# A change to a kernel

A Trainium2 kernel in Tile for eight cores. Each change is traced through the code before it is run; then its result is given, and at the end why.

## The inputs

From the reference program:

~~~python
D_MODEL = 2048
BATCH = 1
SEQ = 128
DEPTH = 1
DEC_BATCH = 1
DEC_SEQ = 512
PAST_LEN = 256
GRID_W = 64
N_HEADS_A = 8
HEAD_K = 128
HEAD_V = 128
WIDTH_A = N_HEADS_A * HEAD_V
N_GROUPS_B = 8
GROUP_C = 128
WIDTH_B = N_GROUPS_B * GROUP_C
MIX_WIDTH = WIDTH_A + WIDTH_B
SGU_CHUNK = 128
DELTA_CHUNK = 64
SHORT_CONV = 5
FFN_CONV = 3
D_FF = 5632
N_MOD = 6
EPS = 1e-6
QK_WIDTH = N_HEADS_A * HEAD_K
QKV_WIDTH = 2 * QK_WIDTH + WIDTH_A
IN_OFFSETS = (QKV_WIDTH, QKV_WIDTH + WIDTH_A, QKV_WIDTH + WIDTH_A + 2 * N_HEADS_A,
              QKV_WIDTH + WIDTH_A + 4 * N_HEADS_A, QKV_WIDTH + WIDTH_A + 4 * N_HEADS_A + WIDTH_B)
P_IN = QKV_WIDTH + WIDTH_A + 4 * N_HEADS_A + 2 * WIDTH_B
kernel_name = "hybrid_gdn_gmlp_flow_step"
_first_inputs = setup_float32
_narrow_inputs = setup_float32
~~~

The reference program's inputs, by name, type and shape, before any split over the cores:

~~~text
x_prompt: bfloat16 [1, 128, 2048]
x_sample: bfloat16 [1, 512, 2048]
state_fwd: bfloat16 [1, 1, 8, 128, 128]
state_bwd: bfloat16 [1, 1, 8, 128, 128]
c: bfloat16 [1, 2048]
c_ctx: bfloat16 [2048]
w_ada: bfloat16 [1, 2048, 12288]
b_ada: bfloat16 [1, 12288]
norm1_w: bfloat16 [1, 2048]
w_in: bfloat16 [1, 2048, 6176]
conv_a_w: bfloat16 [1, 1, 5, 3072]
a_log: bfloat16 [1, 2, 8]
dt_bias: bfloat16 [1, 2, 8]
gdn_norm_w: bfloat16 [1, 128]
sgu_norm_w: bfloat16 [1, 1024]
sgu_w: bfloat16 [1, 8, 128, 128]
sgu_b: bfloat16 [1, 8, 128]
w_out: bfloat16 [1, 2048, 2048]
norm2_w: bfloat16 [1, 2048]
w_up: bfloat16 [1, 2048, 11264]
ffn_conv_w: bfloat16 [1, 3, 3, 11264]
ffn_conv_b: bfloat16 [1, 11264]
w_down: bfloat16 [1, 5632, 2048]
final_norm_w: bfloat16 [2048]
~~~

## The kernel

This version passes the check below. Parts that the changes do not touch are left out, as marked.

~~~python
from collections import deque
import ml_dtypes
import numpy as np
import concourse.bass as bass
from concourse import mybir
F32 = mybir.dt.float32
BF = mybir.dt.bfloat16
A = mybir.AluOpType
AF = mybir.ActivationFunctionType
AX = mybir.AxisListType.X
SP = {mybir.EngineType.SP}
ALLC = ("core_a", "core_b", "hbm")
GROUPS = [list(range(8))]
D = 2048
KT = 16
EPS = 1e-6
FF = 704
LEVELS = (1, 2, 4, 8, 16, 32, 64)
def input_shard_spec():
    return {
        "c": (None, ALLC),
        "c_ctx": (ALLC,),
# ... lines 23 to 60 left out
def kernel(tc, ins, outs):
    nc = tc.nc
    te, ve, se, po, sy = nc.tensor, nc.vector, nc.scalar, nc.gpsimd, nc.sync
    def exchange(out, src, stream=None, **pat):
        with tc.collective(replica_groups=GROUPS, shared_outs=[out], sems=1, stream=stream) as cc:
            (recv,) = cc.sems
            inc = cc.remote_dma_broadcast_einops(out, src, remote_sem=recv, **pat)
            cc.wait_inc(recv, inc, acquire=[out])
    def gather(out, src, pattern="R p f -> S p R f", stream=None):
        exchange(out, src, stream, repeat=pattern)
    def alltoall(out, src, pattern="R p S f -> S p R f", stream=None):
        exchange(out, src, stream, rearrange=pattern)
    pid = nc.partition_id()
# ... lines 74 to 82 left out
    def at(kb, shape, dt, name, bufs=1):
        return bg.tile(shape, dt, name=name, offset=int(kb * 1024), bufs=bufs)
    def bank(tag="f", dt=F32):
        return psp.tile([128, 512 if dt == F32 else 1024], dt, name="ps_" + tag, tag=tag)
    ca = per.tile([128, 256], BF, name="ca")
    sy.dma_start(out=ca[:], in_=ca_d[:, :])
    ident, ones = ca[:, 0:128], ca[:, 128:256]
    stA, stB, stC, stD = (per.tile([128, 128], BF, name="st" + n) for n in "ABCD")
    for st_ in (stB, stA, stD, stC):
        ve.memset(st_[:], 0.0)
    def rows(ap):
        return ap.rearrange("(a p) -> a p", p=128)
# ... lines 95 to 105 left out
    wab = per.tile([128, KT, 32], BF, name="wab")
    NCB = 256 + 512 + 7 * 128
    cb = per.tile([128, NCB], BF, name="cb")
# ... lines 109 to 111 left out
    adb = per.tile([128, 2, 2], BF, name="adb")
    wq = at(20, [128, 3, KT, 128], BF, "wq")
    wt = at(36, [128, 2, KT, 128], BF, "wt")
    wu = at(32, [128, KT, 128], BF, "wu")
    st0 = per.tile([128, 2, 128], BF, name="st0")
    sguw = per.tile([128, 128], BF, name="sguw")
    sgub = per.tile([1, 128], BF, name="sgub")
    snw = per.tile([128, 128], BF, name="snw")
    xo = per.tile([128, 5, 256], BF, name="xo")
    ada2 = [at(56 + 8 * q, [128, 2, 2048], BF, f"ada2_{q}") for q in range(4)]
    wo = at(100, [128, KT, 256], BF, "wo")
    def load_x(i):
        sy.dma_start(out=xt[i][:], in_=ins["x_prompt"][0] if i == 0 else ins["x_sample"][0, (i - 1) * 128 : i * 128, :])
    def load_w(dst, col):
        sy.dma_start(out=dst, in_=w_in[:, :, bass.ds(col + pid * 128, 128)])
    mhalf = per.tile([128, 1], F32, name="mhalf")
    po.memset(mhalf[:], -0.5)
    epst = per.tile([128, 1], F32, name="epst")
    po.memset(epst[:], EPS)
    def rsqrt(out, src):
        return po.tensor_tensor(out, src, mhalf[0 : out.shape[0], :].to_broadcast([out.shape[0], out.shape[-1]]), op=A.pow)
    def rsqrt_act(out, src, scale):
        return se.activation(out, src, AF.Abs_reciprocal_sqrt, scale=scale, bias=epst[0 : out.shape[0], :])
# ... lines 135 to 142 left out
    csil = per.tile([128, 2, 2], BF, name="csil")
# ... lines 144 to 146 left out
    colA = per.tile([128, 128], F32, name="colA")
    mods = per.tile([128, 96, 2], F32, name="mods")
    def ada_mm(wtile, lo, n, pm):
        for t in range(n):
            for k in range(2):
                te.matmul(
                    pm[:, (lo + t) * 2 : (lo + t) * 2 + 2],
                    lhsT=wtile[:, k, t * 128 : (t + 1) * 128],
                    rhs=csil[:, k, :],
                    start=k == 0,
                    stop=k == 1,
                )
    def mod_sum(lo, n, rec):
        o = mods[:, lo : lo + n].rearrange("p t v -> p (t v)")
        ve.tensor_reduce(o, rec.rearrange("p r f -> p f r"), axis=AX, op=A.add)
        ve.tensor_tensor(
            mods[:, lo : lo + n],
            mods[:, lo : lo + n],
            colA[:, lo : lo + n].unsqueeze(2).to_broadcast([128, n, 2]),
            op=A.add,
        )
    ssx = per.tile([128, 6], F32, name="ssx")
    rsx = per.tile([128, 6], F32, name="rsx")
    hT = at(0, [128, KT, 640], BF, "hT")
    hflat = hT[:].rearrange("p k t -> p (k t)")
    def ss_act(i, a, b, c):
        se.activation(hflat[:, i * D + a : i * D + b], xt[i][:, a:b], AF.Square, accum_out=ssx[:, c : c + 1])
    def ss_dve(i, a, b, c):
        ve.scalar_tensor_tensor(
            hflat[:, i * D + a : i * D + b], xt[i][:, a:b], 1.0, xt[i][:, a:b], A.mult, A.mult, accum_out=ssx[:, c : c + 1]
        )
    def rstd_x(i):
        ve.tensor_scalar(rsx[:, i : i + 1], ssx[:, i : i + 1], 1.0 / D, EPS, A.mult, A.add)
        rsqrt(rsx[:, i : i + 1], rsx[:, i : i + 1])
    def scale_x(i):
        ve.tensor_scalar(xt[i][:], xt[i][:], rsx[:, i : i + 1], None, A.mult)
    first = per.tile([1, 1], BF, name="first")
    first_f = per.tile([1, 1], F32, name="first_f")
    a1 = per.tile([128, 16, 2], F32, name="a1")
# ... lines 186 to 272 left out
    CH = (0, 1, 4, 2, 3)
    GR = ((0, 1), (1, 3), (3, 5))
# ... lines 275 to 278 left out
    ZT = []
    for g, (lo, hi) in enumerate(GR):
# ... lines 281 to 285 left out
        for m in LEVELS:
            w_ = 2 * n * (128 + m)
            zz.append(zall[:, o : o + w_].rearrange("p (q f) -> p q f", q=2 * n))
            o += w_
        ZT.append(zz)
    XX = at(47.5, [128, 5, 2, 256], BF, "XX")
    po.tensor_copy(
        XX[:].rearrange("p c d (s f) -> p (c d s) f", s=2), ident.unsqueeze(1).to_broadcast([128, 20, 128])
    )
    def small(name, dt=F32, shape=(128, 5, 2)):
        return per.tile(list(shape), dt, name=name)
    zm = per.tile([128, 7, 2, 128], BF, name="zm")
    wabs = per.tile([128, KT, 4], BF, name="wabs")
    abt = per.tile([128, 5, 4], F32, name="abt")
    spt, sneg, srel, glog, beta, ebe, lnb = (
        small(n) for n in ("spt", "sneg", "srel", "glog", "beta", "ebe", "lnb")
    )
    ealog = small("ealog", shape=(128, 2))
    ghl = small("ghl", BF, (128, 2, 5, 2))
    gc, ngc, kdx, egl, egc, beg = (small(n) for n in ("gc", "ngc", "kdx", "egl", "egc", "beg"))
    E = per.tile([128, 5, 4, 128], BF, name="E")
    colB = per.tile([128, 16], F32, name="colB")
    gnw = per.tile([128, 1], F32, name="gnw")
    dconv = at(139.875, [128, 15, 128], BF, "dconv")
    kq = at(146.5, [128, 5, 256], BF, "kq")
    kn = at(128, [128, 5, 128], BF, "kn")
    qn = at(129.25, [128, 5, 128], BF, "qn")
    vb = at(130.5, [128, 5, 2, 128], BF, "vb")
    kbg = at(133, [128, 5, 2, 128], BF, "kbg")
    kqT = at(52.5, [128, 5, 256], BF, "kqT")
    vv = at(151.5, [128, 5, 128], BF, "vv")
    ssq, rqk = small("ssq"), small("rqk")
    ja = per.tile([128, 128], BF, name="ja")
    jk = per.tile([128, 128], BF, name="jk")
    colC = per.tile([128, 110], F32, name="colC")
    i32 = per.tile([128, 32], BF, name="i32")
    m2 = per.tile([128, 128], F32, name="m2")
    mo = per.tile([128, 4, 2, 2], F32, name="mo")
    a2 = per.tile([128, 2, 2], F32, name="a2")
    sg = per.tile([128, 5, 128], BF, name="sg")
    gsv = at(149, [128, 5, 128], BF, "gsv")
    uT = at(150.25, [128, 640], BF, "uT")
    sst = per.tile([128, 5], F32, name="sst")
    rsv = per.tile([128, 5], F32, name="rsv")
    ssr = per.tile([128, 8, 5], F32, name="ssr")
    swT = per.tile([128, 128], BF, name="swT")
    obT = per.tile([128, 640], BF, name="obT")
    svn = at(152.75, [128, 5, 128], BF, "svn")
    idf = per.tile([128, 128], F32, name="idf")
    sso = per.tile([128, 5], F32, name="sso")
    rso = per.tile([128, 5], F32, name="rso")
    oaS = [per.tile([128, n], BF, name=f"oaS{q}") for q, n in enumerate((128, 256, 256))]
    og = per.tile([128, 5, 128], BF, name="og")
    Sb = per.tile([128, 2, 4, 128], BF, name="Sb")
    sto = per.tile([128, 2, 128], BF, name="sto")
    xoT = at(42.25, [128, 2, 640], BF, "xoT")
    nth = [0]
    def scratch():
        nth[0] += 1
        return at(44 + nth[0] % 3, [128, 256], F32, f"th{nth[0]}")
    def silu2(dst, src, n):
        for a in range(0, n, 256):
            b = min(n, a + 256)
            th = scratch()
            se.activation(th[:, 0 : b - a], src[:, a:b], AF.Tanh, scale=0.5)
            ve.scalar_tensor_tensor(dst[:, a:b], th[:, 0 : b - a], 1.0, src[:, a:b], A.add, A.mult)
    fills = deque()
    def fill(n):
        while n > 0 and fills:
            fills.popleft()()
            n -= 1
    def fill_project(w, evac_s, evac_p):
        box = {}
        def sample(k):
            if k == 0:
                box["s"] = bank("f")
            for kk in (k, k + 1):
                te.matmul(
                    box["s"][:], lhsT=w[:, kk, :], rhs=hT[:, kk, 128:640], start=kk == 0, stop=kk == KT - 1
                )
            if k == KT - 2:
                evac_s(box["s"][:])
        def prompt(k):
            if k == 0:
                box["p"] = bank("f")
            for kk in range(k, k + 8):
                te.matmul(
                    box["p"][:, 0:128], lhsT=w[:, kk, :], rhs=hT[:, kk, 0:128], start=kk == 0, stop=kk == KT - 1
                )
            if k == KT - 8:
                evac_p(box["p"][:, 0:128])
        fills.extend([lambda k=k: sample(k) for k in range(0, KT, 2)])
        fills.extend([lambda k=k: prompt(k) for k in range(0, KT, 8)])
    def fill_tokmajor(w, evac):
        box = {}
        def piece(i, k):
            if k == 0 and i in (1, 0):
                box[i == 0] = bank("f")
            p = box[i == 0]
            o = p[:, 0:128] if i == 0 else p[:, (i - 1) * 128 : i * 128]
            for kk in range(k, k + 8):
                te.matmul(
                    o, lhsT=hT[:, kk, i * 128 : (i + 1) * 128], rhs=w[:, kk, :], start=kk == 0, stop=kk == KT - 1
                )
            if k == 8 and i == 4:
                evac(slice(1, 5), p[:])
            if k == 8 and i == 0:
                evac(slice(0, 1), p[:, 0:128])
        fills.extend([lambda i=i, k=k: piece(i, k) for i in (1, 2, 3, 4, 0) for k in (0, 8)])
    def conv_in(j):
        fill_project(
            wq[:, j],
            lambda p: se.copy(xpad[:, j, 134:646], p),
            lambda p: ve.tensor_copy(xpad[:, j, 2:130], p),
        )
    def conv5(dst, i, j):
        off = 0 if i == 0 else 132 + (i - 1) * 128
        for s in range(5):
            te.matmul(
                dst, lhsT=xpad[:, j, off + s : off + s + 128], rhs=dconv[:, j * 5 + s, :], start=s == 0, stop=s == 4
            )
    def cols(ap, m, par):
        return ap.rearrange("p (b t m) -> p b t m", t=2, m=m)[:, :, par, :]
    def cols2(ap, m, par):
        return ap.rearrange("p d (b t m) -> p d b t m", t=2, m=m)[:, :, :, par, :]
    def compact(ap, m):
        return ap.rearrange("p d (b m) -> p d b m", m=m)
    def ATt(i, d):
        return E[:, i, 2 * d, :]
    def XT(i, d):
        return XX[:, CH.index(i), d, (1 - d) * 128 : (1 - d) * 128 + 128]
    ET = mybir.EngineType
    ordered = tc.manual_schedule(engines={ET.PE, ET.DVE, ET.Activation, ET.Pool})
# ... lines 419 to 423 left out
    conv_in(1)
    fill(99)
    pab = bank("g")
    for i in range(5):
        for k in range(KT):
            te.matmul(
                pab[:, i * 4 : i * 4 + 4],
                lhsT=hT[:, k, i * 128 : (i + 1) * 128],
                rhs=wabs[:, k, :],
                start=k == 0,
                stop=k == KT - 1,
            )
    pB2 = bank("g", BF)
    te.transpose(pB2[:, 0:128], stD[:], ident)
    ve.tensor_copy(abt[:].rearrange("p c q -> p (c q)"), pab[:, 0:20])
    ve.tensor_tensor(spt[:], abt[:, :, 0:2], adb[:, 1, :].unsqueeze(1).to_broadcast([128, 5, 2]), op=A.add)
    ve.tensor_scalar(srel[:], spt[:], 0.0, None, A.max)
    ve.scalar_tensor_tensor(sneg[:], srel[:], -2.0, spt[:], A.mult, A.add)
    se.activation(ealog[:], adb[:, 0, :], AF.Exp)
    se.activation(ebe[:], abt[:, :, 2:4], AF.Exp, scale=-1.0)
    se.activation(sneg[:], sneg[:], AF.Exp)
    ve.tensor_scalar(ebe[:], ebe[:], 1.0, None, A.add)
    ve.reciprocal(beta[:], ebe[:])
    se.activation(sneg[:], sneg[:], AF.Ln, bias=1.0)
    se.activation(lnb[:], ebe[:], AF.Ln)
    ve.tensor_copy(colB[:], pB2[:, 0:16])
    ve.tensor_tensor(spt[:], srel[:], sneg[:], op=A.add)
    ve.scalar_tensor_tensor(glog[:], spt[:], -1.0, ealog[:].unsqueeze(1).to_broadcast([128, 5, 2]), A.mult, A.mult)
    ve.tensor_copy(ghl[:, 0], glog[:])
# ... lines 453 to 460 left out
    conv_in(0)
    fill(99)
    pg = bank("g")
    for d in range(2):
# ... lines 465 to 471 left out
    ve.tensor_tensor(
        kdx[:].rearrange("p c d -> p (c d)"), pg[:, 10:20], gc[:].rearrange("p c d -> p (c d)"), op=A.subtract
    )
    se.activation(egl[:].rearrange("p c d -> p (c d)"), pg[:, 10:20], AF.Exp)
    se.activation(egc[:], gc[:], AF.Exp)
    se.activation(kdx[:], kdx[:], AF.Exp)
    ve.tensor_tensor(beg[:], beta[:], egc[:], op=A.mult)
    ve.tensor_scalar(beta[:], beta[:], 0.5, None, A.mult)
    def conv_kq(c):
        i = CH[c]
        pc = bank("g")
        conv5(pc[:, 0:128], i, 0)
        conv5(pc[:, 128:256], i, 1)
        silu2(kq[:, i, :], pc, 256)
    def decays(c):
        i = CH[c]
        pE = bank("f")
        te.matmul(pE[:], lhsT=ident, rhs=negm, start=True, stop=False)
        for d in range(2):
            for h in range(2):
                te.matmul(
                    pE[:, d * 256 : d * 256 + 256],
                    lhsT=ghl[:, h, i, d : d + 1].to_broadcast([128, 128]),
                    rhs=cum[:, d, :].unsqueeze(1).to_broadcast([128, 2, 128]),
                    start=False,
                    stop=h == 1 and d == 1,
                )
        for d in range(2):
            se.activation(E[:, i, 2 * d, :], pE[:, d * 256 : d * 256 + 128], AF.Exp, bias=ngc[:, i, d : d + 1])
            se.activation(
                E[:, i, 2 * d + 1, :],
                pE[:, d * 256 + 128 : d * 256 + 256],
                AF.Exp,
                bias=lnb[:, i, d : d + 1],
                scale=-1.0,
            )
    def norm_a(g):
        lo, hi = GR[g]
        for c in range(lo, hi):
            i = CH[c]
            se.activation(ja[:], kq[:, i, 0:128], AF.Square, accum_out=ssq[:, c, 0:1])
            ve.scalar_tensor_tensor(
                jk[:], kq[:, i, 128:256], 1.0, kq[:, i, 128:256], A.mult, A.mult, accum_out=ssq[:, c, 1:2]
            )
        rg = rqk[:, lo:hi].rearrange("p c a -> p (c a)")
        ve.tensor_scalar(rg, ssq[:, lo:hi].rearrange("p c a -> p (c a)"), 4.0 * EPS, None, A.add)
        return rsqrt(rg, rg)
    def norm_b(g):
        for c in range(*GR[g]):
            i = CH[c]
            ve.tensor_scalar(kn[:, i, :], kq[:, i, 128:256], rqk[:, c, 1:2], None, A.mult)
            ve.tensor_scalar(qn[:, i, :], kq[:, i, 0:128], rqk[:, c, 0:1], 128.0**-0.5, A.mult, A.mult)
            pT = bank("g", BF)
            te.transpose(pT[:, 0:128], qn[:, i, :], ident)
            te.transpose(pT[:, 128:256], kn[:, i, :], ident)
            se.copy(kqT[:, i, :], pT[:, 0:256])
    def norm_c(g):
        for c in range(*GR[g]):
            i = CH[c]
            pG = bank("g")
            te.matmul(pG[:, 0:256], lhsT=kqT[:, i, 128:256], rhs=kqT[:, i, :], start=True, stop=True)
            Ei = E[:, i].rearrange("p (d f) t -> p d (f t)", f=2)
            ve.tensor_tensor(Ei, pG[:, 0:256].unsqueeze(1).to_broadcast([128, 2, 256]), Ei, op=A.mult)
    conv_in(2)
    def conv_v(cs):
        p = bank("f")
        for n, i in enumerate(cs):
            conv5(p[:, n * 128 : (n + 1) * 128], i, 2)
        silu2(vv[:, cs[0] : cs[-1] + 1].rearrange("p c e -> p (c e)"), p, 128 * len(cs))
    fills.extend([lambda: conv_v((1, 2)), lambda: conv_v((3, 4)), lambda: conv_v((0,))])
    box2 = {}
    def ada_piece(q, h):
        if q == 0 and h == 0:
            box2["pm"] = bank("f")
        for t in range(8 * h, 8 * h + 8):
            for k in range(2):
                o = (q * 16 + t) * 2
                te.matmul(
                    box2["pm"][:, o : o + 2],
                    lhsT=ada2[q][:, k, t * 128 : (t + 1) * 128],
                    rhs=csil[:, k, :],
                    start=k == 0,
                    stop=k == 1,
                )
        if q == 3 and h == 1:
            ve.tensor_copy(m2[:], box2["pm"][:, 0:128])
    fills.extend([lambda q=q, h=h: ada_piece(q, h) for q in range(4) for h in range(2)])
    kdec = at(136, [128, 5, 2, 128], BF, "kdec")
    qdec = at(138.5, [128, 5, 2, 128], BF, "qdec")
    qdT = at(141, [128, 5, 2, 128], BF, "qdT")
    nwT = at(143.5, [128, 5, 2, 128], BF, "nwT")
    def kbgs(g):
        for c in range(*GR[g]):
            for d in range(2):
                i = CH[c]
                po.tensor_scalar(kbg[:, i, d, :], kn[:, i, :], beg[:, i, d : d + 1], 0.0, A.mult, A.add)
    wup = {}
    def operands():
        for i in CH:
            for d in range(2):
                po.tensor_scalar(vb[:, i, d, :], vv[:, i, :], beta[:, i, d : d + 1], 0.0, A.mult, A.add)
                po.tensor_scalar(kdec[:, i, d, :], kn[:, i, :], kdx[:, i, d : d + 1], 0.0, A.mult, A.add)
        for i in CH[1:]:
            for d in range(2):
                po.tensor_scalar(qdec[:, i, d, :], qn[:, i, :], egc[:, i, d : d + 1], 0.0, A.mult, A.add)
    def modulation():
        box2["mr2"] = at(20, [128, 8, 128], F32, "mr2")
        gather(box2["mr2"][:], m2[:])
        wup_src = ins["w_up"][0].rearrange("(t p) n -> p t n", p=128)
        for j in (3, 0, 1, 2):
            w_ = wup[j] = at(56 + 11 * j, [128, 4, 1408], BF, f"wup{j}")
            for o, c, n in ((0, 0, FF), (768, 5632, 640), (FF, 6272, 64)):
                sy.dma_start(
                    out=w_[:, :, o : o + n], in_=wup_src[:, 4 * j : 4 * j + 4, bass.ds(c + pid * FF, n)]
                )
    def ffn_conv_cols():
        pC_ = bank("g", BF)
        te.transpose(pC_[:, 0:128], stC[:], ident)
        ve.tensor_copy(colC[:], pC_[:, 0:110])
        for q in range(4):
            ve.tensor_copy(i32[32 * q : 32 * q + 32, :], ident[32 * q : 32 * q + 32, 32 * q : 32 * q + 32])
    fills.append(modulation)
    fills.append(operands)
    fills.append(ffn_conv_cols)
    def evac_g(sl, p):
        n = (sl.stop - sl.start) * 128
        silu2(sg[:, sl].rearrange("p c e -> p (c e)"), p, n)
    def evac_sv(sl, p):
        se.activation(gsv[:, sl].rearrange("p c e -> p (c e)"), p, AF.Gelu_apprx_tanh)
        for i in range(sl.start, sl.stop):
            se.activation(ja[:], gsv[:, i, :], AF.Square, accum_out=sst[:, i : i + 1])
    def after_sv():
        gather(ssr[:], sst[:], stream="s")
    fill_tokmajor(wt[:, 0], evac_sv)
    fills.append(after_sv)
    fill_tokmajor(wt[:, 1], evac_g)
    fill_project(
        wu,
        lambda p: se.activation(uT[:, 128:640], p, AF.Gelu_apprx_tanh),
        lambda p: se.activation(uT[:, 0:128], p, AF.Gelu_apprx_tanh),
    )
    def merge_a(li, m, g):
        lo, hi = GR[g]
        nq = 2 * (hi - lo)
        z = ZT[g][li]
        p1 = bank("g")
        for c in range(lo, hi):
            for d in range(2):
                par = 1 - d
                q = 2 * (c - lo) + d
                te.matmul(
                    p1[:, q * 64 : q * 64 + 64],
                    lhsT=E[:, CH[c], 2 * d + 1, :],
                    rhs=cols(XX[:, c, d, par * 128 : par * 128 + 128], m, par),
                    start=True,
                    stop=True,
                )
        ve.tensor_tensor(
            cols2(z[:, :, m : m + 128], m, 0),
            compact(p1[:, 0 : nq * 64].rearrange("p (q t) -> p q t", t=64), m),
            compact(zm[:, li].rearrange("p c (d t) -> p (c d) t", d=2)[:, 0:nq], m),
            op=A.mult,
        )
        return p1
    def merge_b(li, m, g, p1):
        lo, hi = GR[g]
        nq = 2 * (hi - lo)
        z = ZT[g][li]
        last = m == 64
        for c in range(lo, hi):
            q = 2 * (c - lo)
            zf, zb = z[:, q, 0:128], z[:, q + 1, m : m + 128]
            Xf, Xb = XX[:, c, 0, 0:128], XX[:, c, 1, 128:256]
            o = q * 64
            te.matmul(p1[:, 256 + o : 320 + o], lhsT=Xf, rhs=cols(zf, m, 1), start=True, stop=True)
            te.matmul(p1[:, o + 64 : o + 128], lhsT=Xb, rhs=cols(zb, m, 0), start=True, stop=True)
            if not last:
                te.matmul(p1[:, 320 + o : 384 + o], lhsT=zb, rhs=cols(Xb, m, 1), start=True, stop=True)
                te.matmul(p1[:, o : o + 64], lhsT=zf, rhs=cols(Xf, m, 0), start=True, stop=True)
        pv_ = p1[:].rearrange("p (s c d t) -> p s c d t", s=2, d=2, t=64)
        if last:
            for s, d in ((1, 0), (0, 1)):
                xv = XX[:, lo:hi, d, s * 192 : s * 192 + 64]
                ve.tensor_tensor(xv, xv, pv_[:, s, 0 : hi - lo, d, :], op=A.add)
            return
        XS = XX[:, lo:hi].rearrange("p c d (s f) -> p (c d) s f", s=2)
        for s in range(2):
            xv = cols2(XS[:, :, s, :], m, s)
            ve.tensor_tensor(
                xv,
                xv,
                compact(p1[:, s * 256 : s * 256 + nq * 64].rearrange("p (q t) -> p q t", t=64), m),
                op=A.add,
            )
    def sgu_a():
        ve.tensor_reduce(rsv[:], ssr[:].rearrange("p r f -> p f r"), axis=AX, op=A.add)
        ve.tensor_scalar(rsv[:], rsv[:], 1.0 / 1024, EPS, A.mult, A.add)
        rsqrt(rsv[:], rsv[:])
        pw_ = bank("f", BF)
        te.transpose(pw_[:, 0:128], sguw[:], ident)
        ve.tensor_copy(swT[:], pw_[:, 0:128])
    def sgu_b():
        pmx, pmp = bank("f"), bank("f")
        for i in range(5):
            ve.scalar_tensor_tensor(svn[:, i, :], gsv[:, i, :], rsv[:, i : i + 1], snw[:], A.mult, A.mult)
            o = pmp[:, 0:128] if i == 0 else pmx[:, (i - 1) * 128 : i * 128]
            te.matmul(o, lhsT=svn[:, i, :], rhs=swT[:], start=True, stop=False)
            te.matmul(o, lhsT=ones[0:1, :], rhs=sgub[:], start=False, stop=True)
        ve.tensor_tensor(obT[:, 128:640], pmx[:], uT[:, 128:640], op=A.mult)
        ve.tensor_tensor(obT[:, 0:128], pmp[:, 0:128], uT[:, 0:128], op=A.mult)
    vn = at(52.5, [128, 5, 2, 128], BF, "vn")
    Sf = at(55, [128, 2, 128], F32, "Sf")
    x1 = at(37, [128, 2, 640], F32, "x1")
    SETS = ((0, 128, 0), (128, 256, 1), (384, 256, 1))
    def out_mm(chunks, lo):
        po_ = bank("g")
        for c, i in enumerate(chunks):
            o = po_[:, c * 128 : (c + 1) * 128]
            n = 0
            for d in range(2):
                s = i - 1 if d == 0 else 4 - i
                if i > 0:
                    sb = st0[:, d, :] if s == 0 else Sb[:, d, s, :]
                    te.matmul(o, lhsT=qdT[:, i, d, :], rhs=sb, start=n == 0, stop=False)
                    n += 1
                te.matmul(o, lhsT=ATt(i, d), rhs=vn[:, i, d, :], start=n == 0, stop=d == 1)
                n += 1
            se.activation(ja[:], o, AF.Square, accum_out=sso[:, lo + c : lo + c + 1])
        return po_
    def out_gate(po_, chunks, lo):
        for c, i in enumerate(chunks):
            ve.scalar_tensor_tensor(
                og[:, lo + c, :], po_[:, c * 128 : (c + 1) * 128], rso[:, lo + c : lo + c + 1], sg[:, i, :], A.mult, A.mult
            )
    def out_a(chunks, lo):
        po_ = out_mm(chunks, lo)
        hi = lo + len(chunks)
        rsqrt_act(rso[:, lo:hi], sso[:, lo:hi], 1.0 / 128)
        out_gate(po_, chunks, lo)
    def out_b(chunks, lo, dst):
        pto = bank("g", BF)
        for c, i in enumerate(chunks):
            te.transpose(pto[:, c * 128 : (c + 1) * 128], og[:, lo + c, :], ident)
        ve.tensor_scalar(dst, pto[:, 0 : len(chunks) * 128], gnw[:], None, A.mult)
    stream = ("a", "b", "a")
    oaG = {}
    obg = {}
    xm = [per.tile([128, 2, n], BF, name=f"xm{q}") for q, n in enumerate((130, 256, 256))]
    rsB, h2, sqs, wbanks, ssgs = {}, {}, {}, {}, {}
    def ob_part(si):
        N = SETS[si][1]
        for t in range(2):
            pb = wbanks[si, t] = bank("f")
            for r in range(8):
                te.matmul(
                    pb[:, 0:N], lhsT=wo[:, 8 + r, t * 128 : (t + 1) * 128], rhs=obg[si][:, r], start=r == 0, stop=False
                )
    def oa_part(si):
        c0, N, v = SETS[si]
        for t in range(2):
            pb = wbanks[si, t]
            for r in range(8):
                te.matmul(
                    pb[:, 0:N], lhsT=wo[:, r, t * 128 : (t + 1) * 128], rhs=oaG[si][:, r, :], start=False, stop=r == 7
                )
            xc = x1[:, t, c0 : c0 + N]
            ve.scalar_tensor_tensor(xc, pb[:, 0:N], mo[:, 0, t, v : v + 1], xoT[:, t, c0 : c0 + N], A.mult, A.add)
            if t == 0:
                se.mul(xm[si][:, t, 0:N], xc, a2[:, t, v : v + 1])
            else:
                ve.tensor_scalar(xm[si][:, t, 0:N], xc, a2[:, t, v : v + 1], None, A.mult)
        M = N + 2 if si == 0 else N
        h2[si] = at((154, 116.25, 108)[si], [128, 8, 2, M], BF, f"h2_{si}")
        gather(
            h2[si][:].rearrange("p r t f -> p r (t f)"),
            xm[si][:].rearrange("p t f -> p (t f)"),
            stream=("b", "a", "b")[si],
        )
        sqs[si] = at((148.5, 146.5, 147.5)[si], [128, 2, N], BF, f"sq{si}")
        se.activation(sqs[si][:], x1[:, :, c0 : c0 + N], AF.Square)
    def rstd_gather(si):
        nt = SETS[si][1] // 128
        pss = bank("g")
        for c in range(nt):
            for t in range(2):
                te.matmul(
                    pss[:, c : c + 1],
                    lhsT=sqs[si][:, t, c * 128 : (c + 1) * 128],
                    rhs=ones[:, 0:1],
                    start=t == 0,
                    stop=t == 1,
                )
        ssl = per.tile([128, nt], F32, name=f"ssl{si}")
        se.copy(ssl[:], pss[:, 0:nt])
        ssgs[si] = per.tile([128, 8, nt], F32, name=f"ssg{si}")
        gather(ssgs[si][:], ssl[:], stream=("s", "s", None)[si])
    def rstd_bcast(si):
        nt = SETS[si][1] // 128
        rsl = per.tile([128, nt], F32, name=f"rsl{si}")
        ve.tensor_reduce(rsl[:], ssgs[si][:].rearrange("p r f -> p f r"), axis=AX, op=A.add)
        rsqrt_act(rsl[:], rsl[:], 1.0 / D)
        pbc = bank("g")
        for c in range(nt):
            te.matmul(
                pbc[:, c * 128 : (c + 1) * 128],
                lhsT=rsl[:, c : c + 1].to_broadcast([128, 128]),
                rhs=idf[:],
                start=True,
                stop=True,
            )
        rsB[si] = at((34.5, 52.5, 53.5)[si], [128, nt * 128], F32, f"rsB{si}")
        ve.tensor_copy(rsB[si][:], pbc[:, 0 : nt * 128])
    biasC = per.tile([128, 11, 2], F32, name="biasC")
    padsP = at(158.25, [128, 11, 130], BF, "padsP")
    pd = {}
    def pgrid(ct):
        return pd["s"][:, ct, :].rearrange("p (r f) -> p r f", r=10)
    ORDER = (4, 9, 10, 0, 1, 2, 3, 5, 6, 7, 8)
    cnt = [0]
    def wcols(k, ct):
        o = ct * 128 if ct < 5 else 640 if ct == 10 else 768 + (ct - 5) * 128
        return wup[k // 4][:, k % 4, o : o + 128]
    def up(si, ct):
        N = SETS[si][1]
        M = N + 2 if si == 0 else N
        ps_ = bank("f" if ct % 2 else "g")
        for k in range(KT):
            te.matmul(
                ps_[:, 0:M], lhsT=wcols(k, ct), rhs=h2[si][:, k // 2, k % 2, :], start=k == 0, stop=k == KT - 1
            )
        cnt[0] += 1
# ... lines 803 to 818 left out
    pfills = deque()
    def pfill(n):
        while n > 0 and pfills:
            pfills.popleft()()
            n -= 1
    def diag(ct):
        if ct < 10:
            w_ = colC[:, 0:90].rearrange("p (h t c) -> p h t c", h=2, c=5)[:, ct // 5, :, ct % 5]
        else:
            w_ = colC[:, 90:99]
        po.tensor_tensor(
            dgp[:, ct],
            i32[:].unsqueeze(1).to_broadcast([128, 9, 32]),
            w_.unsqueeze(2).to_broadcast([128, 9, 32]),
            op=A.mult,
        )
    pfills.extend([lambda ct=ct: diag(ct) for ct in range(11)])
    def bcol(blocks, name):
        b = per.tile([128, 4], F32, name=name)
        def row(i):
            for cg, ct in blocks[i]:
                po.tensor_copy(
                    b[32 * cg : 32 * cg + 32, i : i + 1], colC[32 * i : 32 * i + 32, 99 + ct : 100 + ct]
                )
        pfills.extend([lambda i=i: row(i) for i in range(4)])
        return b
    TAIL = (
        ((0, 4), (1, 10), (2, 9)),
# ... lines 847 to 850 left out
    GATE = tuple(tuple((j, j) for j in range(4)) for _ in range(4))
    VAL = tuple(tuple((j, 5 + j) for j in range(4)) for _ in range(4))
    bT, bG, bV = bcol(TAIL, "bT"), bcol(GATE, "bG"), bcol(VAL, "bV")
    po.memset(padsP[:, :, 0:1], 0.0)
    po.memset(padsP[:, :, 129:130], 0.0)
    held = deque()
    def slot(g, li, n=0):
        p1 = merge_a(li, LEVELS[li], g)
        flush()
        held.append((li, LEVELS[li], g, p1))
        fill(n)
    def flush():
        while held:
            merge_b(*held.popleft())
    conv_kq(0)
    norm_a(0)
    decays(0)
    conv_kq(1)
    conv_kq(2)
    norm_a(1)
    norm_b(0)
    decays(1)
    fill(3)
    norm_c(0)
    decays(2)
    conv_kq(3)
    slot(0, 0, 2)
    conv_kq(4)
    norm_a(2)
    norm_b(1)
    flush()
    fill(2)
    slot(0, 1, 2)
    decays(3)
    norm_c(1)
    flush()
    fill(2)
    kbgs(1)
    slot(0, 2, 2)
    norm_b(2)
    decays(4)
    flush()
    fill(5)
    norm_c(2)
    fill(5)
    kbgs(2)
    for n, (g, li) in enumerate(
        ((1, 0), (0, 3), (2, 0), (1, 1), (0, 4), (2, 1), (1, 2), (0, 5), (2, 2), (1, 3), (0, 6), (2, 3))
    ):
        slot(g, li, 3)
        if n in (3, 4, 5, 6, 7, 8):
            pfill(2)
        if n == 7:
            mod_sum(32, 64, box2["mr2"][:])
            ve.tensor_copy(mo[:], mods[:, 32:96].rearrange("p (m t) v -> p m t v", m=4)[:, :, bass.ds(pid * 2, 2), :])
            ve.scalar_tensor_tensor(
                a2[:], mo[:, 2], 1.0, colA[:, 112:114].unsqueeze(2).to_broadcast([128, 2, 2]), A.add, A.mult
            )
            ve.tensor_copy(xm[0][:, :, 128:130], mo[:, 1])
        if n == 9:
            sgu_a()
    for d in range(2):
        pv = bank("g")
        te.matmul(pv[:, 0:128], lhsT=XT(0, d), rhs=vb[:, 0, d, :], start=True, stop=True)
        if d == 0:
            ve.tensor_copy(vn[:, 0, d, :], pv[:, 0:128])
        else:
            se.copy(vn[:, 0, d, :], pv[:, 0:128])
    fill(99)
    slot(1, 4)
    pP = out_mm((0,), 0)
    ve.tensor_scalar(rso[:, 0:1], sso[:, 0:1], 1.0 / 128, EPS, A.mult, A.add)
    rsqrt(rso[:, 0:1], rso[:, 0:1])
    sgu_b()
    obg[0] = at(32.5, [128, 8, 128], BF, "obg0")
    gather(obg[0][:], obT[:, 0:128], stream="s")
    slot(2, 4)
    out_gate(pP, (0,), 0)
    out_b((0,), 0, oaS[0][:])
    oaG[0] = at(30.5, [128, 8, 128], BF, "oaG0")
    gather(oaG[0][:], oaS[0][:], stream="a")
    for i in CH[1:]:
        pQ = bank("g", BF)
        for d in range(2):
            te.transpose(pQ[:, d * 128 : d * 128 + 128], qdec[:, i, d, :], ident)
        se.copy(qdT[:, i].rearrange("p d t -> p (d t)"), pQ[:, 0:256])
    slot(1, 5)
    slot(2, 5)
    slot(1, 6)
    slot(2, 6)
    flush()
    for t in range(2):
        px = bank("f", BF)
        for i in range(5):
            te.transpose(px[:, i * 128 : (i + 1) * 128], xo[:, i, t * 128 : (t + 1) * 128], ident)
        ve.tensor_copy(xoT[:, t, :], px[:, 0:640])
    for i in CH[1:]:
        pw = bank("g")
        for d in range(2):
            te.matmul(pw[:, d * 128 : d * 128 + 128], lhsT=kbg[:, i, d, :], rhs=XT(i, d), start=True, stop=True)
        se.mul(nwT[:, i].rearrange("p d t -> p (d t)"), pw[:, 0:256], -1.0)
    obgs = at(108, [128, 8, 512], BF, "obgs")
    obg[1], obg[2] = obgs[:, :, 0:256], obgs[:, :, 256:512]
    gather(obgs[:], obT[:, 128:640])
    ve.tensor_copy(idf[:], ident)
    for s in range(4):
        pvs = []
        for d in range(2):
            i = 1 + s if d == 0 else 4 - s
            sb = st0[:, d, :] if s == 0 else Sb[:, d, s, :]
            pv = bank("g")
            pvs.append(pv)
            te.matmul(pv[:, 0:128], lhsT=XT(i, d), rhs=vb[:, i, d, :], start=True, stop=False)
            te.matmul(pv[:, 0:128], lhsT=nwT[:, i, d, :], rhs=sb, start=False, stop=True)
            if d == 0:
# ... lines 966 to 968 left out
        if s < 3:
            for d in range(2):
                i = 1 + s if d == 0 else 4 - s
                te.matmul(pvs[d][:, 128:256], lhsT=kdec[:, i, d, :], rhs=vn[:, i, d, :], start=True, stop=True)
            for f32 in range(2):
                for d in range(2):
                    i = 1 + s if d == 0 else 4 - s
                    sf = st0[:, d, :] if s == 0 else Sf[:, d, :]
                    o = Sf[:, d, :] if f32 else Sb[:, d, s + 1, :]
                    ve.scalar_tensor_tensor(o, sf, egl[:, i, d : d + 1], pvs[d][:, 128:256], A.mult, A.add)
        if s == 0:
            ob_part(0)
        if s == 1:
            oa_part(0)
            rstd_gather(0)
        pfill(4)
    rsqrt_act(first_f[:], epst[0:1, :], 1.0)
    out_a((1, 2), 1)
    out_b((1, 2), 1, oaS[1][:])
    oaG[1] = at(124.25, [128, 8, 256], BF, "oaG1")
    gather(oaG[1][:], oaS[1][:], stream="a")
    out_a((3, 4), 3)
    out_b((3, 4), 3, oaS[2][:])
    oaG[2] = at(30.5, [128, 8, 256], BF, "oaG2")
    gather(oaG[2][:], oaS[2][:], stream="b")
    pvs = []
    for d in range(2):
        pv = bank("g")
        te.matmul(pv[:, 128:256], lhsT=kdec[:, 0, d, :], rhs=vn[:, 0, d, :], start=True, stop=True)
        se.copy(sto[:, d, :], pv[:, 128:256])
    rstd_bcast(0)
    pfill(99)
    for ct in ORDER[:3]:
        up(0, ct)
    ob_part(1)
    oa_part(1)
    for ct in ORDER[3:5]:
        up(0, ct)
    rstd_gather(1)
    ob_part(2)
# ... lines 1009 to 1015 left out
    str_ = at(149, [128, 8, 256], BF, "str")
    gather(str_[:], sto[:].rearrange("p d e -> p (d e)"), stream="s")
    for d in range(2):
        sy.dma_start(out=outs[2 + d][0, 0].rearrange("h k e -> k h e"), in_=str_[:, :, d * 128 : d * 128 + 128])
    wdn = at(0, [128, 6, D], BF, "wdn")
    wd = ins["w_down"][0]
    for n, b in enumerate((0, 1, 2, 4)):
        sy.dma_start(out=wdn[32 * n : 32 * n + 32, 4, :], in_=wd[512 + 32 * b : 544 + 32 * b, :])
    for n, b in enumerate((3, 5)):
        sy.dma_start(out=wdn[32 * n : 32 * n + 32, 5, :], in_=wd[512 + 32 * b : 544 + 32 * b, :])
    for i in range(4):
        for j in range(4):
            sy.dma_start(
                out=wdn[32 * j : 32 * j + 32, i, :], in_=wd[128 * j + 32 * i : 128 * j + 32 * i + 32, :]
            )
    pads = pd["s"] = at(131.75, [128, 11, 660], BF, "pads")
    po.memset(pads[:, :, 0:66], 0.0)
    po.memset(pads[:, :, 594:660], 0.0)
    po.memset(pads[:, :, 65:659].rearrange("p c (r f) -> p c r f", f=66)[:, :, :, 0:2], 0.0)
    CS = ((0, 128), (128, 192), (320, 320))
    actT = at(45, [128, 6, 640], BF, "actT")
    def conv(blocks, si):
        pcs = [bank("f") for _ in range(4)]
        order = [(i, cg, ct) for i in range(4) for cg, ct in blocks[i]]
        r0, nr = ((1, 0), (0, 3), (3, 5))[si]
        for tap in range(9) if si else range(3, 6):
            dy, dx = tap // 3, tap % 3
            for i, cg, ct in order:
                r = slice(32 * i, 32 * i + 32)
                te.matmul(
                    pcs[i][32 * cg : 32 * cg + 32, 0 : CS[si][1]],
                    lhsT=dgp[r, ct, tap, :],
                    rhs=pgrid(ct)[r, r0 + dy : r0 + dy + nr, dx : dx + 64] if si else padsP[r, ct, dx : dx + 128],
                    start=tap == (0 if si else 3),
                    stop=tap == (8 if si else 5),
                    tile_position=(32 * i, 32 * cg),
                    skip_group_check=True,
                )
        return pcs
    gts = {}
    def conv_tail(si):
        c0, N = CS[si]
        pcs = conv(TAIL, si)
        base = (165.25, 116.25, 119.25)[si]
        u_ = N / 512
        gtl = at(base + 4 * u_, [128, 2, N], BF, f"gtl{si}")
        gt5 = [at(base + (6 + q) * u_, [128, N], BF, f"gt5{si}_{q}") for q in range(2)]
        c = slice(c0, c0 + N)
        for i in range(4):
            src = pcs[i][:, 0:N]
# ... lines 1066 to 1070 left out
        for i in range(4):
            src = pcs[i][:, 0:N]
            if i < 2:
                ve.scalar_tensor_tensor(
                    actT[32 * i : 32 * i + 32, 4, c], src[64:96], bT[64:96, i : i + 1], gtl[64:96, i, :], A.add, A.mult
                )
            else:
                o = actT[64:128, 4, c] if i == 2 else actT[0:64, 5, c]
                ve.scalar_tensor_tensor(
                    o, src[64:128], bT[64:128, i : i + 1], gt5[i - 2][64:128, :], A.add, A.mult
                )
    def conv_gate(si):
        c0, N = CS[si]
        gts[si] = at((165.25, 116.25, 119.25)[si], [128, 4, N], BF, f"gts{si}")
        pcs = conv(GATE, si)
        for i in range(4):
            se.activation(gts[si][:, i, :], pcs[i][:, 0:N], AF.Silu, bias=bG[:, i : i + 1])
    def conv_val(si):
        c0, N = CS[si]
        pcs = conv(VAL, si)
        for i in range(4):
            ve.scalar_tensor_tensor(
                actT[:, i, c0 : c0 + N], pcs[i][:, 0:N], bV[:, i : i + 1], gts[si][:, i, :], A.add, A.mult
            )
    KORD = (4, 5, 0, 1, 2, 3)
    DOWN = (
# ... lines 1097 to 1101 left out
    def down(g, tags="fg"):
        c0, N, _ = DOWN[g]
        part = at((161.25, 124.5, 62, 74)[g], [128, 16, N], BF, f"part{g}")
        for t in range(16):
            ps_ = bank(tags[t % 2])
            for n, k in enumerate(KORD):
                kk = 64 if k == 5 else 128
                te.matmul(
                    ps_[:, 0:N],
                    lhsT=wdn[0:kk, k, t * 128 : (t + 1) * 128],
                    rhs=actT[0:kk, k, c0 : c0 + N],
                    start=n == 0,
                    stop=n == 5,
# ... lines 1115 to 1120 left out
        alltoall(rec[:], part[:].rearrange("p (s t) f -> p s (t f)", s=8))
        return rec
    def finish_tokens(g, rec):
        c0, N, tiles = DOWN[g]
# ... lines 1125 to 1158 left out
        rsy = per.tile([128, nt], F32, name=f"rsy{g}")
# ... lines 1160 to 1203 left out
~~~

## The check

Each version is built for the chip and then run in the instruction-level simulator with its race detector on. The run must end, and the outputs must be finite and agree with the reference within bounds. A version can fail by a data race, a semaphore race, a deadlock, NaN or inf, wrong values, a read of memory that it has not written, or a refusal by the build. The simulator fills memory that was never written with NaN and refuses most reads of bytes that still belong to an earlier tile. Tile gives a tile its slot at its first write; tiles of one tag take their slots in the order in which the code first writes them, while other ready work may be reordered; a deadlock over slots is found when the kernel is built.

## Change 1, to the kernel above

~~~diff
--- before.py
+++ after.py
@@ -374,8 +374,9 @@
                 )
             if k == KT - 8:
                 evac_p(box["p"][:, 0:128])
-        fills.extend([lambda k=k: sample(k) for k in range(0, KT, 2)])
-        fills.extend([lambda k=k: prompt(k) for k in range(0, KT, 8)])
+        p_ = [lambda k=k: prompt(k) for k in range(0, KT, 8)]
+        s_ = [lambda k=k: sample(k) for k in range(0, KT, 2)]
+        return p_, s_
     def fill_tokmajor(w, evac):
         box = {}
         def piece(i, k):
@@ -391,13 +392,14 @@
                 evac(slice(1, 5), p[:])
             if k == 8 and i == 0:
                 evac(slice(0, 1), p[:, 0:128])
-        fills.extend([lambda i=i, k=k: piece(i, k) for i in (1, 2, 3, 4, 0) for k in (0, 8)])
+        return [[lambda i=i, k=k: piece(i, k) for i in c for k in (0, 8)] for c in ((0,), (1, 2, 3, 4))]
     def conv_in(j):
-        fill_project(
+        p_, s_ = fill_project(
             wq[:, j],
             lambda p: se.copy(xpad[:, j, 134:646], p),
             lambda p: ve.tensor_copy(xpad[:, j, 2:130], p),
         )
+        fills.extend(p_ + s_)
     def conv5(dst, i, j):
         off = 0 if i == 0 else 132 + (i - 1) * 128
         for s in range(5):
@@ -538,7 +540,7 @@
         for n, i in enumerate(cs):
             conv5(p[:, n * 128 : (n + 1) * 128], i, 2)
         silu2(vv[:, cs[0] : cs[-1] + 1].rearrange("p c e -> p (c e)"), p, 128 * len(cs))
-    fills.extend([lambda: conv_v((1, 2)), lambda: conv_v((3, 4)), lambda: conv_v((0,))])
+    fills.extend([lambda: conv_v((0,)), lambda: conv_v((1, 2)), lambda: conv_v((3, 4))])
     box2 = {}
     def ada_piece(q, h):
         if q == 0 and h == 0:
@@ -566,13 +568,12 @@
                 i = CH[c]
                 po.tensor_scalar(kbg[:, i, d, :], kn[:, i, :], beg[:, i, d : d + 1], 0.0, A.mult, A.add)
     wup = {}
-    def operands():
-        for i in CH:
-            for d in range(2):
-                po.tensor_scalar(vb[:, i, d, :], vv[:, i, :], beta[:, i, d : d + 1], 0.0, A.mult, A.add)
-                po.tensor_scalar(kdec[:, i, d, :], kn[:, i, :], kdx[:, i, d : d + 1], 0.0, A.mult, A.add)
-        for i in CH[1:]:
-            for d in range(2):
+    def operands(c):
+        i = CH[c]
+        for d in range(2):
+            po.tensor_scalar(vb[:, i, d, :], vv[:, i, :], beta[:, i, d : d + 1], 0.0, A.mult, A.add)
+            po.tensor_scalar(kdec[:, i, d, :], kn[:, i, :], kdx[:, i, d : d + 1], 0.0, A.mult, A.add)
+            if i:
                 po.tensor_scalar(qdec[:, i, d, :], qn[:, i, :], egc[:, i, d : d + 1], 0.0, A.mult, A.add)
     def modulation():
         box2["mr2"] = at(20, [128, 8, 128], F32, "mr2")
@@ -591,8 +592,6 @@
         for q in range(4):
             ve.tensor_copy(i32[32 * q : 32 * q + 32, :], ident[32 * q : 32 * q + 32, 32 * q : 32 * q + 32])
     fills.append(modulation)
-    fills.append(operands)
-    fills.append(ffn_conv_cols)
     def evac_g(sl, p):
         n = (sl.stop - sl.start) * 128
         silu2(sg[:, sl].rearrange("p c e -> p (c e)"), p, n)
@@ -602,14 +601,19 @@
             se.activation(ja[:], gsv[:, i, :], AF.Square, accum_out=sst[:, i : i + 1])
     def after_sv():
         gather(ssr[:], sst[:], stream="s")
-    fill_tokmajor(wt[:, 0], evac_sv)
+    for part_ in fill_tokmajor(wt[:, 0], evac_sv):
+        fills.extend(part_)
     fills.append(after_sv)
-    fill_tokmajor(wt[:, 1], evac_g)
-    fill_project(
+    g_p, g_s = fill_tokmajor(wt[:, 1], evac_g)
+    u_p, u_s = fill_project(
         wu,
         lambda p: se.activation(uT[:, 128:640], p, AF.Gelu_apprx_tanh),
         lambda p: se.activation(uT[:, 0:128], p, AF.Gelu_apprx_tanh),
     )
+    fills.extend(g_p + u_p)
+    fills.append(ffn_conv_cols)
+    n_late = len(g_s + u_s)
+    fills.extend(g_s + u_s)
     def merge_a(li, m, g):
         lo, hi = GR[g]
         nq = 2 * (hi - lo)
@@ -670,15 +674,16 @@
         pw_ = bank("f", BF)
         te.transpose(pw_[:, 0:128], sguw[:], ident)
         ve.tensor_copy(swT[:], pw_[:, 0:128])
-    def sgu_b():
-        pmx, pmp = bank("f"), bank("f")
-        for i in range(5):
+    def sgu_b(ch):
+        pmx = bank("f")
+        n = len(ch) * 128
+        c0 = ch[0] * 128
+        for q, i in enumerate(ch):
             ve.scalar_tensor_tensor(svn[:, i, :], gsv[:, i, :], rsv[:, i : i + 1], snw[:], A.mult, A.mult)
-            o = pmp[:, 0:128] if i == 0 else pmx[:, (i - 1) * 128 : i * 128]
+            o = pmx[:, q * 128 : q * 128 + 128]
             te.matmul(o, lhsT=svn[:, i, :], rhs=swT[:], start=True, stop=False)
             te.matmul(o, lhsT=ones[0:1, :], rhs=sgub[:], start=False, stop=True)
-        ve.tensor_tensor(obT[:, 128:640], pmx[:], uT[:, 128:640], op=A.mult)
-        ve.tensor_tensor(obT[:, 0:128], pmp[:, 0:128], uT[:, 0:128], op=A.mult)
+        ve.tensor_tensor(obT[:, c0 : c0 + n], pmx[:, 0:n], uT[:, c0 : c0 + n], op=A.mult)
     vn = at(52.5, [128, 5, 2, 128], BF, "vn")
     Sf = at(55, [128, 2, 128], F32, "Sf")
     x1 = at(37, [128, 2, 640], F32, "x1")
@@ -864,51 +869,46 @@
             merge_b(*held.popleft())
     conv_kq(0)
     norm_a(0)
-    decays(0)
     conv_kq(1)
     conv_kq(2)
     norm_a(1)
+    conv_kq(3)
+    conv_kq(4)
     norm_b(0)
+    decays(0)
+    norm_a(2)
+    fill(1)
+    norm_c(0)
     decays(1)
-    fill(3)
-    norm_c(0)
+    norm_b(1)
+    slot(0, 0, 1)
     decays(2)
-    conv_kq(3)
-    slot(0, 0, 2)
-    conv_kq(4)
-    norm_a(2)
-    norm_b(1)
     flush()
-    fill(2)
-    slot(0, 1, 2)
+    fill(1)
+    kbgs(1)
+    norm_b(2)
+    norm_c(1)
+    slot(0, 1)
     decays(3)
-    norm_c(1)
+    fill(1)
     flush()
-    fill(2)
-    kbgs(1)
+    kbgs(2)
+    decays(4)
+    norm_c(2)
     slot(0, 2, 2)
-    norm_b(2)
-    decays(4)
-    flush()
-    fill(5)
-    norm_c(2)
-    fill(5)
-    kbgs(2)
     for n, (g, li) in enumerate(
-        ((1, 0), (0, 3), (2, 0), (1, 1), (0, 4), (2, 1), (1, 2), (0, 5), (2, 2), (1, 3), (0, 6), (2, 3))
+        ((1, 0), (2, 0), (0, 3), (1, 1), (2, 1), (0, 4), (1, 2), (2, 2), (0, 5), (1, 3), (2, 3), (0, 6), (1, 4))
     ):
-        slot(g, li, 3)
-        if n in (3, 4, 5, 6, 7, 8):
-            pfill(2)
-        if n == 7:
+        slot(g, li, 2 if n < 3 else 3)
+        if 3 <= n <= 7:
+            operands(n - 3)
+        if n == 10:
             mod_sum(32, 64, box2["mr2"][:])
             ve.tensor_copy(mo[:], mods[:, 32:96].rearrange("p (m t) v -> p m t v", m=4)[:, :, bass.ds(pid * 2, 2), :])
             ve.scalar_tensor_tensor(
                 a2[:], mo[:, 2], 1.0, colA[:, 112:114].unsqueeze(2).to_broadcast([128, 2, 2]), A.add, A.mult
             )
             ve.tensor_copy(xm[0][:, :, 128:130], mo[:, 1])
-        if n == 9:
-            sgu_a()
     for d in range(2):
         pv = bank("g")
         te.matmul(pv[:, 0:128], lhsT=XT(0, d), rhs=vb[:, 0, d, :], start=True, stop=True)
@@ -916,29 +916,32 @@
             ve.tensor_copy(vn[:, 0, d, :], pv[:, 0:128])
         else:
             se.copy(vn[:, 0, d, :], pv[:, 0:128])
-    fill(99)
-    slot(1, 4)
+    fill(max(0, len(fills) - n_late))
+    slot(2, 4)
     pP = out_mm((0,), 0)
     ve.tensor_scalar(rso[:, 0:1], sso[:, 0:1], 1.0 / 128, EPS, A.mult, A.add)
     rsqrt(rso[:, 0:1], rso[:, 0:1])
-    sgu_b()
-    obg[0] = at(32.5, [128, 8, 128], BF, "obg0")
-    gather(obg[0][:], obT[:, 0:128], stream="s")
-    slot(2, 4)
+    sgu_a()
+    slot(1, 5, 2)
     out_gate(pP, (0,), 0)
     out_b((0,), 0, oaS[0][:])
-    oaG[0] = at(30.5, [128, 8, 128], BF, "oaG0")
+    oaG[0] = at(162, [128, 8, 128], BF, "oaG0")
     gather(oaG[0][:], oaS[0][:], stream="a")
+    sgu_b((0,))
+    obg[0] = at(164.25, [128, 8, 128], BF, "obg0")
+    gather(obg[0][:], obT[:, 0:128], stream="s")
+    slot(2, 5, 2)
     for i in CH[1:]:
         pQ = bank("g", BF)
         for d in range(2):
             te.transpose(pQ[:, d * 128 : d * 128 + 128], qdec[:, i, d, :], ident)
         se.copy(qdT[:, i].rearrange("p d t -> p (d t)"), pQ[:, 0:256])
-    slot(1, 5)
-    slot(2, 5)
-    slot(1, 6)
-    slot(2, 6)
+    slot(1, 6, 2)
+    slot(2, 6, 2)
     flush()
+    fill(99)
+    pfill(11)
+    sgu_b((1, 2, 3, 4))
     for t in range(2):
         px = bank("f", BF)
         for i in range(5):
@@ -976,12 +979,10 @@
                     sf = st0[:, d, :] if s == 0 else Sf[:, d, :]
                     o = Sf[:, d, :] if f32 else Sb[:, d, s + 1, :]
                     ve.scalar_tensor_tensor(o, sf, egl[:, i, d : d + 1], pvs[d][:, 128:256], A.mult, A.add)
-        if s == 0:
+        if s == 1:
             ob_part(0)
-        if s == 1:
             oa_part(0)
             rstd_gather(0)
-        pfill(4)
     rsqrt_act(first_f[:], epst[0:1, :], 1.0)
     out_a((1, 2), 1)
     out_b((1, 2), 1, oaS[1][:])
@@ -996,6 +997,10 @@
         pv = bank("g")
         te.matmul(pv[:, 128:256], lhsT=kdec[:, 0, d, :], rhs=vn[:, 0, d, :], start=True, stop=True)
         se.copy(sto[:, d, :], pv[:, 128:256])
+    pads = pd["s"] = at(131.75, [128, 11, 660], BF, "pads")
+    po.memset(pads[:, :, 0:66], 0.0)
+    po.memset(pads[:, :, 594:660], 0.0)
+    po.memset(pads[:, :, 65:659].rearrange("p c (r f) -> p c r f", f=66)[:, :, :, 0:2], 0.0)
     rstd_bcast(0)
     pfill(99)
     for ct in ORDER[:3]:
@@ -1028,10 +1033,6 @@
             sy.dma_start(
                 out=wdn[32 * j : 32 * j + 32, i, :], in_=wd[128 * j + 32 * i : 128 * j + 32 * i + 32, :]
             )
-    pads = pd["s"] = at(131.75, [128, 11, 660], BF, "pads")
-    po.memset(pads[:, :, 0:66], 0.0)
-    po.memset(pads[:, :, 594:660], 0.0)
-    po.memset(pads[:, :, 65:659].rearrange("p c (r f) -> p c r f", f=66)[:, :, :, 0:2], 0.0)
     CS = ((0, 128), (128, 192), (320, 320))
     actT = at(45, [128, 6, 640], BF, "actT")
     def conv(blocks, si):
~~~

### Trace

1. Hunks, in order.
   - `fill_project` returns `p_, s_` (2 prompt and 8 sample pieces) instead of queueing them. `fill_tokmajor` returns two lists, chunk 0 (2 pieces) and chunks 1–4 (8). PSUM tag "f".
   - `conv_in` queues `p_ + s_`. `conv_v((0,))` goes first.
   - `operands` becomes `operands(c)`, outside `fills`. It touches `vb`, `kdec`, `qdec`.
   - `ffn_conv_cols` moves behind the prompt pieces. The 16 late pieces are `g_s + u_s`.
   - `sgu_b(ch)` uses one "f" bank per call.
   - The schedule of `conv_kq`, `norm_*`, `decays`, `slot`, `kbgs` and `fill` changes. `mod_sum` moves to n == 10, and `pfill(2)` goes.
   - `sgu_a` and `sgu_b` move. `oaG[0]` goes to 162 KiB and `obg[0]` to 164.25 KiB. `fill(99)` moves behind the last flush, and `pfill(11)` is added.
   - `ob_part(0)` moves to s == 1, and `pfill(4)` goes. The `pads` tile and its memsets move up.

2. Fill lists. Both `fill_project` callers (`conv_in`, `wu`) and both `fill_tokmajor` callers now extend `fills`. In `piece`, `if k == 0 and i in (1, 0)` opens a bank at i=0 and at i=1. The evacuations at `k == 8 and i == 4` and `k == 8 and i == 0` are each the last piece of their list. `prompt` evacuates at k=8 and `sample` at k=14, both last.

3. Queue positions: `conv_in(2)` 1–10, `conv_v` 11–13, `ada_piece` 14–21, `modulation` 22, sv 23–32, `after_sv` 33, `g_p` 34–35, `u_p` 36–37, `ffn_conv_cols` 38, late 39–54.
   Pieces run: 1+1+1+0+1+2 = 6 before the loop. Trips n=0..2 take 2 each, reaching 12. Trips n=3..12 take 3 each, reaching 42.
   `fill(max(0, len(fills) - n_late))` is then max(0, 12−16) = 0. Four slots take 2 each (50), and `fill(99)` takes the last 4.

4. Does `operands(n - 3)` read `vv` before it is written? The first trip is n=3, after that slot has brought the count to 15. All three `conv_v` pieces end at 13. c runs 0..4, so every chunk is covered. `if i:` skips only chunk 0 of `qdec`, which matches the old `CH[1:]`. `kn` and `qn` come from `norm_b(2)`, before the loop.
   `qdec` (138.5–141 KiB) overlaps `dconv` (139.875–143.625), whose last printed reader is `conv_v`, emitted earlier. Closed.

5. `conv_v((0,))` reads `xpad[:, 2, 0:132]`. Its filling copies are pieces 1–10, prompt first, and nothing reads row 2 earlier. Row halos are set in lines left out.

6. Early schedule. `norm_b(0)` follows `norm_a(0)`. `norm_c(0)` follows `decays(0)`. `norm_c(1)` follows `decays(1)`, `decays(2)` and `norm_b(1)`. `norm_c(2)` follows `decays(3)`, `decays(4)` and `norm_b(2)`. `kbgs(1)` follows `norm_b(1)`, and `kbgs(2)` follows `norm_b(2)`. No product reads an `E` or `kn` chunk that is still to come.

7. Does any `merge_a` read `XX` before the previous level's `merge_b` is emitted? `slot` calls `merge_a` first and then flushes the preceding slot, so one other slot or a `flush()` must lie between two levels of a group.
   Level (0,0) is flushed before `slot(0, 1)`, and (0,1) before `slot(0, 2)`. (0,2) is flushed in slot (1,0), and (0,3) comes two slots later. Middle: (1,1) follows (1,0) with (2,0) and (0,3) between. Last: (1,4) needs (1,3), flushed in (2,3). `XT(0, d)` needs (0,6), flushed in slot (1,4).
   After the loop (2,4), (1,5), (2,5), (1,6), (2,6) alternate, with (2,3) flushed in (0,6) and (1,4) in (2,4). The final `flush()` emits (2,6) before the `nwT` matmuls. Every dependency holds.

8. Bank "g" lifetimes. The worst place is `slot(2, 4)` held, then `pP`, then `merge_a(1, 5)`: three live, and the flush frees the first. The old order reached three as well, with (1,4), `pP` and (2,4). For "f", `g_s` holds one bank from piece 39 (n=11) to `slot(2, 5, 2)`. Beside it `pw_` and one `sgu_b((0,))` bank each have their readers emitted at once: two live, while `conv` holds four. No bank waits for a reader emitted behind a blocked first write.

9. Modulation. Piece 22 runs in n=6 (22–24), after `m2` is copied in piece 21. `mod_sum` reads `mr2` at n=10. `mr2` (20–24 KiB) lies over `wq`, last read in piece 10. `wup` (56–100) lies over `ada2`, last read in piece 21.

10. `sgu_a` reads `ssr`, gathered by piece 33 in n=9. `out_gate(pP, ...)` needs `sg[:, 0]`: piece 35, n=10. `sgu_b((0,))` needs `uT[:, 0:128]`: piece 37, n=11. `swT` and `rsv` come from `sgu_a`. `sgu_b((1, 2, 3, 4))` has c0=128 and n=512, one full bank, and needs `uT[:, 128:640]`, written by the last piece of `fill(99)`. It precedes `gather(obgs[:], obT[:, 128:640])`.
    Each column group ends before the next starts. By the Trainium skill's PSUM page a start flag clears bits and not data, so finished columns survive.

11. Late pieces read `hT` (0–20 KiB), `wu` (32–36) and `wt[:, 1]` (40–44). Is any of it overwritten before `fill(99)`? The old `oaG0` at 30.5 and `obg0` at 32.5 would have hit `wu`, but both have moved. `xoT` (42.25) and `x1` (37) are first written after `fill(99)`. `xoT` also meets the scratch tiles (44–47), whose last user is `evac_g` in `slot(2, 5, 2)`. Closed by order.

12. New places. `oaG0` is 2 KiB, 162–164. `obg0` is 164.25–166.25. Printed neighbours: `padsP` ends near 161.05 and `h2_0` near 158.06. `part0` (161.25) and `gts0` (165.25) come after `oa_part(0)`. The offsets of `zall`, `dgp` and the early tiles are in lines left out. `dgp` is read through `conv(VAL, 2)`. Stream order stays ssr then obg0 on "s", and oaG0 first on "a".

13. Diagonals. `pfills` holds 11 `diag` and 12 `row` entries. `pfill(11)` comes after `ffn_conv_cols` (38), so `colC` and `i32` are written, and it does all diagonals. The 12 rows run in `pfill(99)`. Their readers are the convolutions later on.

14. `pads` is 11·660·2 = 14520 bytes, 131.75–145.93 KiB. It lies over `vb`, `kbg`, `kdec`, `qdec`, `qdT`, part of `nwT` and dead `dconv`. Is one of them still read after the new place? Last readers: `vb` and `nwT` in the s loop, `qdT` in `out_a((3, 4), 3)`, and `kdec` in the `sto` matmul `lhsT=kdec[:, 0, d, :]` just above the new line. All are emitted before, so the memset on GpSimd waits for PE work that needs nothing later from GpSimd. In the printed lines between the new and old place the offset tiles are `rsB`, `h2`, `sq` and `str` (149), all outside the range. Lines 1009–1015 are not visible.

15. `ob_part(0)` at s == 1 stands directly before `oa_part(0)`, so `wbanks` is opened and then closed by `stop=r == 7`. `obg[0]` was gathered long before.

16. Weighing: no printed read precedes its write, and no overlay precedes a last reader. The riskiest access is the early `pads` memset over `kdec`, closed by the `sto` matmul emitted above it. Next is `oaG0`/`obg0` at 162 KiB, where some early tiles' offsets are not visible. The forecast is a pass.

Verdict before the run: it passes the check (chance of passing: 82 in 100).

### Result

The version passed the check.

## Why change 1 passed

A near version read memory that it had not written, or went out of bounds:

~~~text
concourse.bass_interp.WorkerFailure: Worker process crashed during simulation: 1 (exit code 1), 2 (exit code 1), 3 (exit code 1), 4 (exit code 1), 5 (exit code 1), 6 (exit code 1), 7 (exit code 1), 8 (exit code 1)
Worker 1 raised RuntimeError: Attempt to read data for sbuf tensor vv_500 (id: 79) accessed memory that's uninitialized
(The other workers' errors are in this exception's `raised`, and on stderr.)
~~~

From that version to this one:

~~~diff
--- before.py
+++ after.py
@@ -901,6 +901,6 @@
     ):
         slot(g, li, 2 if n < 3 else 3)
-        if n in (1, 3, 4, 5, 6):
-            operands({1: 0, 3: 1, 4: 2, 5: 3, 6: 4}[n])
+        if 3 <= n <= 7:
+            operands(n - 3)
         if n == 10:
             mod_sum(32, 64, box2["mr2"][:])
@@ -926,6 +926,9 @@
     out_gate(pP, (0,), 0)
     out_b((0,), 0, oaS[0][:])
-    oaG[0] = at(30.5, [128, 8, 128], BF, "oaG0")
+    oaG[0] = at(162, [128, 8, 128], BF, "oaG0")
+    gather(oaG[0][:], oaS[0][:], stream="a")
     sgu_b((0,))
+    obg[0] = at(164.25, [128, 8, 128], BF, "obg0")
+    gather(obg[0][:], obT[:, 0:128], stream="s")
     slot(2, 5, 2)
     for i in CH[1:]:
@@ -937,8 +940,5 @@
     slot(2, 6, 2)
     flush()
-    obg[0] = at(164.25, [128, 8, 128], BF, "obg0")
-    gather(obg[0][:], obT[:, 0:128], stream="s")
     fill(99)
-    gather(oaG[0][:], oaS[0][:], stream="a")
     pfill(11)
     sgu_b((1, 2, 3, 4))
~~~

The place easiest to break is `operands(c)`. It used to be one queue entry behind every `conv_v`. Now it is called at fixed loop trips, while `vv` is still written from `fills`, so a count must keep them in order.

Six pieces run before the loop and two in the slot of each of trips 0 to 2. That gives 8, 10 and 12, and 15 after the slot of trip 3, which stands before that trip's `operands` call. `conv_v((0,))` is piece 11, and the other two `conv_v` are 12 and 13. `if 3 <= n <= 7:` therefore makes the first call after all three.

The near version used `operands({1: 0, 3: 1, 4: 2, 5: 3, 6: 4}[n])`. At n=1 only the ten pieces of `conv_in(2)` had run, so `vb[:, 0, d, :]` was computed from `vv[:, 0, :]` before `conv_v((0,))` was even emitted. The message names `vv_500` as uninitialized. It does not name the instruction, but in the printed code only `operands` reads `vv`, no other line of the difference touches `vv`, and the near version's later calls come at count 15 or more, so this is the read.

The rule comes from the code and the check: the queue position decides which access is emitted first, and a read emitted before its only writer finds memory never written or bytes that still belong to an earlier tile.

On a chip. No chip run of this version is shown, and a pass in the simulator leaves that open.

The trace in hindsight. Step 4 decided it, using the count of step 3: 15 pieces at n=3 against 13 needed.

Two statements are false. Step 4 says "`kn` and `qn` come from `norm_b(2)`", but that call covers only chunks 2 and 3. `norm_b(0)` writes chunk 0 and `norm_b(1)` writes chunks 1 and 4. All three precede the loop, so the closure stands. Step 14 gives `rsB`, `h2`, `sq` and `str` as the offset tiles between the new and the old place of `pads`, but `wdn = at(0, [128, 6, D], BF, "wdn")` stands there too. At 0–24 KiB it is also outside the range, so that closure stands as well.

Steps 5, 12 and 14 rested partly on left-out lines: the `xpad` halos, the early offsets near 162 KiB, and the lines after `ob_part(2)`. The pass settles, in the simulator, that none of them breaks the check. It also shows that the pool depth, which is not printed, is enough for the order of banks in step 8.

To carry over. When work leaves a piece queue for fixed loop trips, count the pieces drained before each trip and compare that with the queue position of the piece that writes its operand.
